# A change to a kernel

A Trainium2 kernel in raw Bass. Each change is traced through the code before it is run; then its result is given, and at the end why.

## The inputs

From the reference program:

~~~python
D_MODEL = 1024
BATCH = 1
SEQ = 512
DEPTH = 2
D_MIX = D_MODEL
SSD_HEADS = 8
SSD_HEAD_DIM = 64
SSD_WIDTH = SSD_HEADS * SSD_HEAD_DIM
SSD_GROUPS = 2
SSD_STATE = 128
SSD_CONV = 4
SSD_CHUNK = 128
SSD_CONV_DIM = SSD_WIDTH + 2 * SSD_GROUPS * SSD_STATE
MLA_HEADS = 4
MLA_Q_LORA = 256
MLA_KV_LORA = 128
MLA_NOPE = 64
MLA_ROPE = 32
MLA_V = 64
MLA_QK = MLA_NOPE + MLA_ROPE
MLA_WIDTH = MLA_HEADS * MLA_V
ROPE_BASE = 10000.0
MOBA_HEADS = 4
MOBA_HEAD_DIM = 64
MOBA_WIDTH = MOBA_HEADS * MOBA_HEAD_DIM
MOBA_BLOCK = 256
MOBA_TOPK = 3
Q_BLOCK = 128
REL_BUCKETS = 32
REL_MAX_DIST = 128
N_EXPERTS = 16
N_EXPERT_GROUPS = 4
EXPERTS_PER_GROUP = N_EXPERTS // N_EXPERT_GROUPS
TOPK_GROUPS = 1
TOPK_EXPERTS = 2
D_EXPERT = 512
EPS = 1e-6
IN_SIZES = (SSD_WIDTH, SSD_CONV_DIM, SSD_HEADS, MLA_Q_LORA, MLA_KV_LORA, MLA_ROPE, MOBA_WIDTH, MOBA_WIDTH, MOBA_WIDTH)
N_IN = sum(IN_SIZES)
kernel_name = "hybrid_ssd_mla_moba_moe_block"
~~~

The reference program's inputs, by name, type and shape:

~~~text
x: float32 [1, 512, 1024]
c: float32 [1, 1024]
ada_w: float32 [2, 1024, 6144]
ada_b: float32 [2, 6144]
norm_mix_g: float32 [2, 1024]
norm_ffn_g: float32 [2, 1024]
w_in: float32 [2, 1024, 2728]
ssd_conv_w: float32 [2, 4, 1024]
ssd_conv_b: float32 [2, 1024]
ssd_dt_bias: float32 [2, 8]
ssd_a_log: float32 [2, 8]
ssd_d: float32 [2, 8]
ssd_norm_g: float32 [2, 512]
mla_q_norm_g: float32 [2, 256]
mla_w_uq: float32 [2, 256, 384]
mla_kv_norm_g: float32 [2, 128]
mla_w_ukv: float32 [2, 128, 512]
mla_q_gain: float32 [2, 96]
mla_k_gain: float32 [2, 96]
mla_out_g: float32 [2, 256]
moba_q_gain: float32 [2, 64]
moba_k_gain: float32 [2, 64]
moba_out_g: float32 [2, 256]
rel_bias: float32 [32, 4]
w_out: float32 [2, 1024, 1024]
router_w: float32 [1024, 16]
router_bias: float32 [16]
moe_w_gate: float32 [2, 16, 1024, 512]
moe_w_up: float32 [2, 16, 1024, 512]
moe_w_down: float32 [2, 16, 512, 1024]
~~~

## The kernel

This version passes the check below. Parts that the changes do not touch are left out, as marked.

~~~python
from contextlib import ExitStack
import numpy as np
import concourse.bass as bass
from concourse import mybir
F32 = mybir.dt.float32
F32R = mybir.dt.float32r
I32 = mybir.dt.int32
ACT = mybir.ActivationFunctionType
ALU = mybir.AluOpType
AX = mybir.AxisListType
P = 128
S, D, DEPTH = 512, 1024, 2
T = S // P
KD = D // P
NH, HP, NST = 8, 64, 128
NIN = 2728
MH, DQ, DN, DR, DV = 4, 96, 64, 32, 64
NE, DE = 16, 512
NOV = 7
NTL = NE + 1
# ... lines 21 to 24 left out
Z0, DT0, CQ0, CKV0, KR0, MQ0, MK0, MV0, NPROJ = 0, 512, 520, 776, 904, 936, 1192, 1448, 1704
C_ID, C_TRI, C_NEG, C_STR, C_ONE, C_MASK = 0, 128, 256, 384, 512, 640
# ... lines 27 to 42 left out
    half = DR // 2
# ... lines 44 to 69 left out
class Counted:
    def __init__(self, eng, sem):
        self.eng, self.sem, self.n = eng, sem, 0
    def __call__(self, ins):
# ... lines 74 to 80 stand in the diff
        address[name] = -(-nc.sbuf_base // 32) * 32
        return ctx.enter_context(nc.sbuf_tensor(name, shape, dt))
    sems = []
    def sem(name):
        sems.append(ctx.enter_context(nc.semaphore(name)))
        return sems[-1]
    x = sb("x", [P, T, D])
    mod = sb("mod", [P, 6 * D])
    gain = sb("gain", [P, D])
    actT = sb("actT", [P, KD, S])
    cst = sb("cst", [P, C_N])
    biasm = sb("biasm", [P, MH, S])
    rw = sb("rw", [P, KD, NE])
    rbias = sb("rbias", [P, NE])
    csil = sb("csil", [P, KD])
    prow = sb("prow", [64, P])
    pcol = sb("pcol", [P, 64])
    hpar = sb("hpar", [P, 3, NH])
# ... lines 99 to 103 left out
    ring = sb("ring", [P, 3, 4096])
# ... lines 105 to 108 left out
    def view(off, *dims, of=work):
        n = int(np.prod(dims))
        v = of[:, off:off + n]
        if len(dims) == 2:
            return v.rearrange("p (a b) -> p a b", a=dims[0])
        if len(dims) == 3:
            return v.rearrange("p (a b c) -> p a b c", a=dims[0], b=dims[1])
        return v
    proj = view(0, T, NPROJ)
# ... lines 118 to 120 left out
    s0 = 10944
# ... lines 122 to 137 left out
    sq = view(s0 + 1536, 1536)
    rtmp = view(s0 + 3584, 4, 320)
# ... lines 140 to 145 stand in the diff
    cqT = actT[:, 0:3, :]
    qrow = actT[:, 3:6, :].rearrange("p a b -> p (a b)").rearrange("p (t n) -> p t n", t=T)
    slots = [ring[:, n, :] for n in range(3)] + [view(4096 * n, 4096) for n in range(3)]
# ... lines 149 to 162 left out
    IN_ORDER = (1, 2, 3, 0, 4, 5)
# ... lines 164 to 171 left out
    u, au, ex, y1, r1, dt, dta = (sv(8 + 32 * k, 32) for k in range(7))
    eac, tend, cd, lny = (sv(264 + 32 * k, 32) for k in range(4))
    cums = sv(740, 64)
    acs, tot = cums[:, 0:32], cums[:, 32:64]
    ealog = sv(392, 8)
    ss_c, rs_c = sv(400, 8), sv(408, 8)
# ... lines 178 to 199 left out
    ps = [ctx.enter_context(nc.psum_tensor(f"ps{n}", [P, 512], F32)) for n in range(8)]
# ... lines 201 to 206 left out
    ones = cst[:, C_ONE:C_ONE + P]
    epsc = cst[:, C_EPS:C_EPS + 1]
    par = sem("small_params_loaded")
    gain_ld = sem("gain_loaded")
    next_ld = [sem(f"next_ada_block{b}_loaded") for b in range(4)]
# ... lines 212 to 217 stand in the diff
    slot_ld = [sem(f"slot{n}_loaded") for n in range(6)]
    vch = sem("vector_step")
# ... lines 220 to 226 stand in the diff
    pcol_sb = sem("params_in_columns")
    xss = sem("x_squares_summed")
    g_used = sem("gain_used")
# ... lines 230 to 237 left out
    silu_dn = sem("conv_silu_done")
    sp_u = sem("dt_abs_done")
    sp_e = sem("dt_exp_done")
    sp_y = sem("dt_one_plus_exp_done")
    sp_l = sem("dt_log_done")
# ... lines 243 to 247 left out
    c_ss = sem("latent_squares_summed")
# ... lines 249 to 272 left out
    qkv_ps = sem("mla_qkv_in_psum")
# ... lines 274 to 307 left out
    xt_ev = sem("expert_tokens_columns_out")
# ... lines 309 to 311 left out
    gu_ps = sem("gate_up_in_psum")
    sil = sem("gate_silu_done")
    hid_dn = sem("hidden_done")
# ... lines 315 to 333 left out
# ... lines 334 to 340 stand in the diff
            if b == 3:
                sp.wait_ge(next_ps, 1)
            src = A["ada_w"][bass.ds(layer, 1), :, 512 * b:512 * b + 512].rearrange("l (k p) n -> p (l k) n", p=P)
            sp.dma_start(slots[where[b]].rearrange("p (k n) -> p k n", k=KD), src).then_inc(next_ld[b], 16)
    def first_ada_bias(sp, layer):
        sp.dma_start(mod[:, 0:2 * D], A["ada_b"][bass.ds(layer, 1), 0:2 * D].broadcast_to([P, 2 * D])).then_inc(next_b, 16)
    def first_ada_sums(pe, where, banks):
        for b, bank in enumerate(banks):
            pe.wait_ge(next_ld[b], 16)
            w = slots[where[b]].rearrange("p (k n) -> p k n", k=KD)
            for k in range(KD):
                mm = pe.matmul(ps[bank][:, :], csil[:, k:k + 1].to_broadcast([P, P]), w[:, k, :],
                               start=k == 0, stop=k == KD - 1)
            mm.then_inc(next_ps, 1)
    def first_ada_out(v, banks):
        v.wait_ge(next_b, 16)
        for b, bank in enumerate(banks):
            v.wait_ge(next_ps, b + 1)
            m_ = mod[:, 512 * b:512 * b + 512]
            v.tensor_tensor(m_, ps[bank][:, :], m_, ALU.add).then_inc(next_ev, 1)
    bias_rows = view(1024, MH, 640)
    with nc.Block() as block:
# ... lines 363 to 398 left out
        def _(a):
            a.wait_ge(acc_ps, 1)
            a.activation(csil[:], ps[5][:, 0:KD], ACT.Silu).then_inc(ach, 1)
            for h in range(MH):
                a.wait_ge(acc_ps, h + 2)
                a.activation(bias_rows[:, h, 0:512], ps[h][:, :], ACT.Copy).then_inc(ach, 1)
# ... lines 405 to 446 stand in the diff
        def at_layer(ap, names="a n"):
            return ap[bass.ds(L, 1)]
# ... lines 449 to 474 stand in the diff
                        (A["mla_q_norm_g"][bass.ds(L, 1)].rearrange("l (f p) -> (l f) p", p=P), 40, 2, P),
                        (A["mla_kv_norm_g"][bass.ds(L, 1)].rearrange("l (f p) -> (l f) p", p=P), 42, 1, P),
                        (A["ssd_norm_g"][bass.ds(L, 1)].rearrange("l (f p) -> (l f) p", p=P), 43, 4, P),
                        (A["mla_out_g"][bass.ds(L, 1)].rearrange("l (f p) -> (l f) p", p=P), 47, 2, P),
                        (A["moba_out_g"][bass.ds(L, 1)].rearrange("l (f p) -> (l f) p", p=P), 49, 2, P),
# ... lines 480 to 505 stand in the diff
                def load_expert(n, j, number):
                    w, k = ((w_gate, KD), (w_up, KD), (w_down, 4))[j]
# ... lines 508 to 521 stand in the diff
# ... lines 522 to 525 left out
                    for j in range(2):
                        sp.wait_ge(gu_ps, 2 * (e - 2) + 1 + j)
                        load_expert(3 * (e % 2) + j, j, number)
                    if e >= 3:
                        sp.wait_ge(y_ps, 2 * (e - 3) + 2)
# ... lines 531 to 544 stand in the diff
                        sp.wait_ge(turn, i + 1)
                        eid = sp.value_load(ctl[0:1, bass.ds(i + 2, 1)], min_val=0, max_val=NE - 1)
                        for j, (w, k) in enumerate(((w_gate, KD), (w_up, KD), (w_down, 4))):
# ... lines 548 to 575 stand in the diff
# ... lines 576 to 590 left out
                for i, b in enumerate(IN_ORDER):
                    wd = in_width[b]
                    w_parts = [in_part(b, half) for half in range(2)]
                    for t in range(T):
                        n = group_no[("in", b, t)]
                        bank_free(n)
                        for k in range(KD):
# ... lines 598 to 601 left out
                            for m, (w_, h_) in enumerate(((hi, hl), (lo, hh), (hi, hh))):
                                first_, last_ = k == 0 and m == 0, k == KD - 1 and m == 2
                                if b in (1, 2):
                                    mm = pe.matmul(ps[n % 2][:, :], w_[:, P * t:P * t + P], h_, start=first_, stop=last_)
# ... lines 606 to 623 stand in the diff
                for c in range(T):
# ... lines 625 to 638 left out
                    for g in range(2):
                        if c > 0:
                            pe.wait_ge(seg_dn, 2 * (c - 1) + g + 1)
                        for h in range(4):
                            col = 8 * c + 4 * g + h
                            pe.matmul(ps[4 + g][:, P * h:P * h + P], ident, negt, start=True, stop=False)
                            mm = pe.matmul(ps[4 + g][:, P * h:P * h + P], dta[:, col:col + 1].to_broadcast([P, P]), tri,
# ... lines 646 to 652 stand in the diff
# ... lines 653 to 658 left out
                    if c > 0:
                        pe.wait_ge(h_dn, c)
                        pe.wait_ge(y_dn, c)
                        for g in range(2):
                            mm = pe.matmul(ps[7][:, 256 * g:256 * g + 256], xbcT[:, 6 + g, cs],
                                           hst[:, 256 * g:256 * g + 256], start=True, stop=True)
# ... lines 665 to 677 stand in the diff
# ... lines 678 to 717 left out
                def pv(n):
# ... lines 719 to 722 left out
                    for k in range(t + 1):
                        v = kv[:, k, 128 * h + DN:128 * h + DN + DV] if h < MH else \
                            proj[:, k, MV0 + HP * (h - MH):MV0 + HP * (h - MH) + HP]
                        mm = pe.matmul(ps[6 + h % 2][:, DV * t:DV * t + DV], pT[:, n % 2, P * k:P * k + P], v,
# ... lines 727 to 736 stand in the diff
# ... lines 737 to 744 left out
# ... lines 745 to 751 stand in the diff
# ... lines 752 to 779 left out
# ... lines 780 to 786 stand in the diff
                        pe.matmul(ps[5][:, NE * t:NE * t + NE], stri if tt == t else ones,
# ... lines 788 to 796 left out
# ... lines 797 to 803 stand in the diff
# ... lines 804 to 850 left out
                with pe.Fori(0, NOV - 1) as i:
                    with pe.If(nov > i + 1):
# ... lines 853 to 871 left out
                        for b in range(2):
                            for k in range(4):
# ... lines 874 to 883 stand in the diff
                def x_squares(after_w_out):
                    for t in range(T):
                        if after_w_out:
                            a.wait_ge(wo_ev, 2 * t + 2)
# ... lines 888 to 911 left out
                a.activation(pcol[:], ps[2][:, 0:64], ACT.Copy).then_inc(pcol_sb, 1)
# ... lines 913 to 915 left out
# ... lines 916 to 921 stand in the diff
                        n = group_no[("in", b, t)]
                        a.wait_ge(acc_ps, n + 1)
# ... lines 924 to 930 left out
                        a.activation(dst, ps[n % 2][:, 0:in_width[b]], ACT.Silu if b == 0 else ACT.Copy
                                     ).then_inc(win_ev, 1)
# ... lines 933 to 954 stand in the diff
                a.activation(eac, acs, ACT.Exp).then_inc(cume, 1)
# ... lines 956 to 961 stand in the diff
# ... lines 962 to 964 left out
                    a.activation(xs[:, c % 2, :], ps[2][:, :], ACT.Copy).then_inc(xs_cp, 1)
# ... lines 966 to 969 left out
                    a.activation(bmcb[:, c % 2, :], ps[3][:, :], ACT.Copy).then_inc(bm_cp, 1)
# ... lines 971 to 976 stand in the diff
                                     accum_out=ss_y[:, 2 * c + g:2 * c + g + 1]).then_inc(ysq, 1)
                for t in range(T):
                    a.wait_ge(qkv_ps, 2 * t + 1)
                    a.activation(qrow[:, t, :], ps[4 + t % 2][:, 0:384], ACT.Copy).then_inc(qkv_ev, 1)
# ... lines 981 to 1082 left out
                with a.Fori(0, NOV - 1) as i:
                    with a.If(nov > i + 1):
# ... lines 1085 to 1091 left out
                        a.activation(hT, ps[4][:, :].rearrange("p (k n) -> p k n", k=4), ACT.Copy).then_inc(ov_he, 1)
            @block.vector
            def _(v):
# ... lines 1095 to 1105 stand in the diff
                        n = 2 * t + b
                        v.wait_ge(acc_ps, group_no[("out", b, t)] + 1)
# ... lines 1108 to 1120 left out
                def in_weights_lo(i):
                    for half in range(2):
                        raw, lo, hi = in_part(IN_ORDER[i], half)
                        v.wait_ge(in_w_hi, 2 * i + half + 1)
                        v.tensor_tensor(lo, raw, hi.bitcast(F32), ALU.subtract).then_inc(in_w_lo, 1)
                def h_rows(base, shift, scale):
# ... lines 1127 to 1133 stand in the diff
                        if base:
# ... lines 1135 to 1147 left out
                in_weights_lo(1)
# ... lines 1149 to 1155 stand in the diff
                    y_ = yt[:, f % 2, :]
                    step(v.tensor_scalar(y_, xbcT[:, f, 3:3 + S], pcol[:, 24 + f:25 + f], pcol[:, 32 + f:33 + f],
                                         ALU.mult, ALU.add))
                    for k in (2, 1, 0):
                        ins = v.scalar_tensor_tensor(y_, xbcT[:, f, k:k + S], pcol[:, 8 * k + f:8 * k + f + 1], y_,
                                                     ALU.mult, ALU.add)
                        if k:
# ... lines 1163 to 1199 stand in the diff
                                    ).then_inc(c_ev, 1)
# ... lines 1201 to 1256 left out
                for c in range(T):
# ... lines 1258 to 1264 stand in the diff
                    step(v.tensor_reduce(ss_h[:, col:col + 16], s_.rearrange("p (a n) -> p a n", a=16), AX.X, ALU.add))
                v.wait_ge(y_dn, 4)
# ... lines 1267 to 1279 stand in the diff
                sq4 = sq[:, 0:T * DR].rearrange("p (t n) -> p t n", t=T)
                step(v.tensor_tensor(sq4, kr, kr, ALU.mult))
# ... lines 1282 to 1288 stand in the diff
                    raw, lo, hi = out_part(b, half)
# ... lines 1290 to 1336 left out
                for n in range(8 * T):
# ... lines 1338 to 1344 left out
                        head_out(h - 1)
# ... lines 1346 to 1352 stand in the diff
                                     bc(rs_y[:, 8:12].unsqueeze(2), T, 256), ALU.mult))
                v.tensor_tensor(proj[:, :, MQ0:MQ0 + 256], proj[:, :, MQ0:MQ0 + 256],
                                bc(rs_y[:, 12:16].unsqueeze(2), T, 256), ALU.mult).then_inc(yn, 1)
                for j in range(KD):
                    v.wait_ge(yc_hi, j + 1)
                    v.scalar_tensor_tensor(yL[:, j, :], ps[2 + j % 4][:, :], pcol[:, 43 + j:44 + j],
# ... lines 1359 to 1364 stand in the diff
# ... lines 1365 to 1400 left out
# ... lines 1401 to 1407 stand in the diff
# ... lines 1408 to 1493 left out
                for t in range(T):
                    v.wait_ge(cg[t], 32)
                    step(v.scalar_tensor_tensor(x[:, t, :], chosen[:, 2 * t, :], w12[:, 0, t:t + 1], x[:, t, :],
# ... lines 1497 to 1504 stand in the diff
                def rstd(dst, src, width, done):
# ... lines 1506 to 1510 left out
                g.wait_ge(h_ps, 2 * T)
# ... lines 1512 to 1520 stand in the diff
                        g.wait_ge(y_dn, c)
                    else:
                        g.wait_ge(h_ps, 2 * T)
# ... lines 1524 to 1529 stand in the diff
# ... lines 1530 to 1603 left out
def kernel(**inputs):
# ... lines 1605 to 1607 left out
    arrays, aps = {}, {}
# ... lines 1609 to 1611 left out
        aps[name] = nc.dram_tensor(f"in_{name}", a.shape, mybir.dt.from_np(a.dtype), kind="ExternalInput").ap()
    cpack, bucket_oh = shape_constants()
    arrays["shape_constants"], arrays["bucket_one_hot"] = cpack, bucket_oh
    cp = nc.dram_tensor("shape_constants", cpack.shape, F32, kind="ExternalInput").ap()
    bo = nc.dram_tensor("bucket_one_hot", bucket_oh.shape, F32, kind="ExternalInput").ap()
    out = nc.dram_tensor("out", (1, S, D), F32, kind="ExternalOutput").ap()
# ... lines 1618 to 1623 stand in the diff
~~~

## The check

Each version is built for the chip and then run in the instruction-level simulator with its race detector on. The run must end, and the outputs must be finite and agree with the reference within bounds. A version can fail by a data race, a semaphore race, a deadlock, NaN or inf, wrong values, a read of memory that it has not written, or a refusal by the build. The simulator fills memory that was never written with NaN and refuses most reads of bytes that still belong to an earlier tile.

## Change 1, to the kernel above

~~~diff
--- before.py
+++ after.py
@@ -74,7 +74,7 @@
         ins.then_inc(self.sem, 1)
         self.n += 1
         self.eng.wait_ge(self.sem, self.n)
-def trunk(nc, A, out, cpack, bucket_oh, relv, hf_rows, y_rows):
+def trunk(nc, A, out, cpack, bucket_oh, relv, hf_rows, y_rows, mod_rows):
     ctx = ExitStack()
     address = {}
     def sb(name, shape, dt=F32):
@@ -140,6 +140,11 @@
     hrow = view(18432, 2, D)
     zeros = view(18688, 512)
     hfrow = view(12288, T, D)
+    ada_half = [ring[:, 0, 2048 * j:2048 * j + 2048].rearrange("p (k n) -> p k n", k=4) for j in range(2)]
+    ada_acc = [gain[:, 512 * j:512 * j + 512] for j in range(2)]
+    yt_sq = view(s0 + 6144, 512)
+    def ada_bias_row(m):
+        return biasm[32 * (m % 4):32 * (m % 4) + 1, m // 4, :]
     def h_row(base, t):
         return hfrow[:, t, :] if base else hrow[:, t % 2, :]
     ws = view(16384, 2, 512)
@@ -212,6 +217,12 @@
     next_b = sem("next_ada_bias_loaded")
     next_ps = sem("next_ada_in_psum")
     next_ev = sem("next_ada_block_out")
+    ada_ld = [sem(f"ada_half{j}_loaded") for j in range(2)]
+    ada_b_ld = sem("ada_bias_rows_loaded")
+    ada_sm = sem("ada_products_added")
+    ada_ps = sem("ada_row_in_psum")
+    ada_row = sem("ada_row_out")
+    row_st = sem("ada_rows_stored")
     modb_ld = sem("mod_bias_loaded")
     bias_ld = sem("attention_bias_loaded")
     zero_wr = sem("further_rows_zeroed")
@@ -220,7 +231,6 @@
     ach = sem("scalar_step")
     gch = sem("gpsimd_step")
     acc_ps = sem("acc_in_psum")
-    ada_ev = sem("ada_block_out")
     win_ev = sem("w_in_block_out")
     wo_ev = sem("w_out_block_out")
     pcol_ps = sem("params_transposed")
@@ -334,7 +344,7 @@
     cdn = sem("token_tile_combined")
     first, last = sems[0].num, sems[-1].num
     assert last - first == len(sems) - 1
-    ADA_AT_START, ADA_AT_END = (0, 1, 2, 0), (3, 0, 1, 3)
+    ADA_AT_START = (0, 1, 2, 0)
     FURTHER = (4, 5, 2)
     def first_ada(sp, layer, where, b0, b1):
         for b in range(b0, b1):
@@ -405,42 +415,40 @@
             a.activation(bias_rows[:, :, 512:640], ps[4][:, :].rearrange("p (h n) -> p h n", h=MH), ACT.Copy
                          ).then_inc(ach, 1)
     nc.all_engine_barrier(sems_to_clear=range(first, last + 1))
-    mixer_loads = [("in", b) for b in IN_ORDER] \
-        + [("ada", 4), ("ada", 5), ("mla", 0)] + [("ada", b) for b in range(6, 11)] \
-        + [("out", 0), ("out", 1), ("ada", 11)]
-    NML = len(mixer_loads)
-    last_load = [max(n for n in range(NML) if (n + 1) % 3 == j) for j in range(3)]
-    load_no = {what: n for n, what in enumerate(mixer_loads)}
+    RING = {("in", b): 1 + i % 2 for i, b in enumerate(IN_ORDER)}
+    RING.update({("mla", 0): 0, ("out", 0): 1, ("out", 1): 2})
+    NADA = 12
+    ADA_AFTER = {5: 0, 7: 1, 10: 2, 11: 3, 13: 4, 14: 5, 17: 6, 18: 7, 21: 8}
+    ADA_ADDS = KD + 1
+    def ada_added(m, half):
+        return ada_sm, ADA_ADDS * m + (KD // 2) * (half + 1)
+    def ada_total_ready(m):
+        return ada_sm, ADA_ADDS * (m + 1)
+    def ada_block(m, layer):
+        return (layer, 4 + m) if m < 8 else ((layer + 1) % DEPTH, m - 8)
     in_width = [min(512, NIN - 512 * b) for b in range(6)]
-    groups = [("in", b, t) for b in IN_ORDER for t in range(T)] \
-        + [("ada", b, 0) for b in range(4, 11)] + [("out", b, t) for t in range(T) for b in range(2)] \
-        + [("ada", 11, 0)]
+    groups = [("in", b, t) for b in IN_ORDER for t in range(T)] + [("out", b, t) for t in range(T) for b in range(2)]
     group_no = {g: n for n, g in enumerate(groups)}
-    def slot_read(n):
-        what, b = mixer_loads[n]
-        if what == "mla":
-            return qkv_ps, 2 * T
+    def read_by_pe(what, b):
         return acc_ps, 1 + max(m for m, g in enumerate(groups) if g[:2] == (what, b))
     w_in_read = max(m for m, g in enumerate(groups) if g[0] == "in") + 1
     def in_part(b, half):
-        n, wd, i = (load_no[("in", b)] + 1) % 3, in_width[b], IN_ORDER.index(b)
+        n, wd, i = RING["in", b], in_width[b], IN_ORDER.index(b)
         cols = slice(4 * wd * half, 4 * wd * (half + 1))
         return slots[n][:, cols], slots_r[n][:, cols], in_hi[2 * (i % 2) + half][:, 0:4 * wd]
     def out_part(b, half):
-        n, cols = (load_no[("out", b)] + 1) % 3, slice(2048 * half, 2048 * (half + 1))
+        n, cols = RING["out", b], slice(2048 * half, 2048 * (half + 1))
         return slots[n][:, cols], slots_r[n][:, cols], out_hi[2 * b + half]
     def out_loaded(b):
-        n = load_no[("out", b)]
-        return slot_ld[(n + 1) % 3], 16 * (n // 3 + 1) + (16 if n % 3 == load_no[("mla", 0)] % 3 else 0)
+        return slot_ld[RING["out", b]], 16 * (len(IN_ORDER) // 2 + 1)
     def in_loaded(b):
-        n = load_no[("in", b)]
-        return slot_ld[(n + 1) % 3], 16 * (n // 3 + 1)
+        return slot_ld[RING["in", b]], 16 * (IN_ORDER.index(b) // 2 + 1)
     def out_before(n, kind):
         return sum(1 for g in groups[:n] if g[0] == kind)
     DQK = [DQ] * MH + [HP] * MH
     o_col = [CQ0 + DV * h for h in range(MH)] + [MQ0 + HP * h for h in range(MH)]
     y_col = [0, 128, 256, 384, CQ0, CQ0 + 128, MQ0, MQ0 + 128]
-    base_ld = [16 * (last_load[j] // 3 + 2) + (16 if (load_no[("mla", 0)] + 1) % 3 == j else 0) for j in range(3)]
+    base_ld = [32 + 16, 64 + 16, 64 + 16]
     def expert_loaded(e, odd, j):
         return slot_ld[3 * odd + j], 8 * (e + 1) if odd else 8 * e + base_ld[j]
     with nc.Fori(0, DEPTH) as L:
@@ -449,26 +457,36 @@
         with nc.Block() as block:
             @block.sync
             def _(sp):
-                def load(what, b, n):
-                    slot = slots[(n + 1) % 3]
-                    if n >= 3:
-                        sp.wait_ge(*slot_read(n - 3))
-                    if what == "ada":
-                        src = A["ada_w"][bass.ds(L, 1), :, 512 * b:512 * b + 512].rearrange("l (k p) n -> p (l k) n", p=P)
-                        dst = slot.rearrange("p (k n) -> p k n", k=KD)
-                    elif what == "in":
-                        w = in_width[b]
+                def load(what, b):
+                    slot, loaded = slots[RING[what, b]], slot_ld[RING[what, b]]
+                    if what == "in":
+                        i, w = IN_ORDER.index(b), in_width[b]
+                        if i >= 2:
+                            sp.wait_ge(*read_by_pe("in", IN_ORDER[i - 2]))
                         src = A["w_in"][bass.ds(L, 1), :, 512 * b:512 * b + w].rearrange("l (k p) n -> p (l k) n", p=P)
                         dst = slot[:, 0:KD * w].rearrange("p (k n) -> p k n", k=KD)
                     elif what == "out":
+                        sp.wait_ge(*read_by_pe("in", IN_ORDER[4 + b]))
                         src = A["w_out"][bass.ds(L, 1), :, 512 * b:512 * b + 512].rearrange("l (k p) n -> p (l k) n", p=P)
                         dst = slot.rearrange("p (k n) -> p k n", k=KD)
                     else:
+                        sp.wait_ge(*ada_added(NADA - 1, 1))
                         src = A["mla_w_uq"][bass.ds(L, 1)].rearrange("l (k p) n -> p (l k) n", p=P)
-                        sp.dma_start(slot[:, 0:768].rearrange("p (k n) -> p k n", k=2), src).then_inc(slot_ld[(n + 1) % 3], 16)
+                        sp.dma_start(slot[:, 0:768].rearrange("p (k n) -> p k n", k=2), src).then_inc(loaded, 16)
                         src = A["mla_w_ukv"][bass.ds(L, 1)].rearrange("l p n -> p (l n)")
                         dst = slot[:, 768:1280]
-                    sp.dma_start(dst, src).then_inc(slot_ld[(n + 1) % 3], 16)
+                    sp.dma_start(dst, src).then_inc(loaded, 16)
+                def load_ada(m):
+                    layer, b = ada_block(m, L)
+                    for half in range(2):
+                        if m:
+                            sp.wait_ge(*ada_added(m - 1, half))
+                        src = A["ada_w"][bass.ds(layer, 1), 512 * half:512 * half + 512, 512 * b:512 * b + 512]
+                        sp.dma_start(ada_half[half], src.rearrange("l (k p) n -> p (l k) n", p=P)).then_inc(ada_ld[half], 16)
+                def load_ada_bias(j):
+                    layer, b = ada_block(4 * j, L)
+                    src = A["ada_b"][bass.ds(layer, 1), 512 * b:512 * b + 2048].rearrange("l (r n) -> (l r) n", r=4)
+                    sp.dma_start(biasm[0:P:32, j, :], src).then_inc(ada_b_ld, 16)
                 sp.wait_ge(pads, 1)
                 rows = [(A["ssd_conv_w"][bass.ds(L, 1)].rearrange("l k (f p) -> (l k f) p", p=P), 0, 32, P),
                         (A["ssd_conv_b"][bass.ds(L, 1)].rearrange("l (f p) -> (l f) p", p=P), 32, 8, P),
@@ -480,26 +498,39 @@
                         (A["mla_q_gain"][bass.ds(L, 1)], 51, 1, DQ), (A["mla_k_gain"][bass.ds(L, 1)], 52, 1, DQ),
                         (A["moba_q_gain"][bass.ds(L, 1)], 53, 1, HP), (A["moba_k_gain"][bass.ds(L, 1)], 54, 1, HP)]
                 sp.dma_start(gain[:], A["norm_mix_g"][bass.ds(L, 1)].broadcast_to([P, D])).then_inc(gain_ld, 16)
-                load(*mixer_loads[0], 0)
+                load("in", IN_ORDER[0])
                 for src, r0, nr, w in rows:
                     sp.dma_start(prow[r0:r0 + nr, 0:w], src).then_inc(par, 16)
                 for n, name in enumerate(("ssd_dt_bias", "ssd_a_log", "ssd_d")):
                     sp.dma_start(hpar[:, n, :], A[name][bass.ds(L, 1)].broadcast_to([P, NH])).then_inc(par, 16)
-                load(*mixer_loads[1], 1)
-                load(*mixer_loads[2], 2)
-                for n, (what, b) in enumerate(mixer_loads):
-                    if n == load_no[("mla", 0)]:
-                        sp.wait_ge(acc_ps, w_in_read)
-                        sp.dma_start(mod[:, 2 * D:], A["ada_b"][bass.ds(L, 1), 2 * D:].broadcast_to([P, 4 * D])
-                                     ).then_inc(modb_ld, 16)
-                        src = bass.AP(tensor=relv.tensor, offset=relv.offset + P - 1,
-                                      ap=[[MH * 640 - 1, P], [640, MH], [1, S]])
-                        sp.dma_start(biasm[:], src).then_inc(bias_ld, 16)
-                    if n >= 3:
-                        load(what, b, n)
-                    if n == load_no[("mla", 0)]:
-                        sp.wait_ge(g_used, 1)
-                        sp.dma_start(gain[:], A["norm_ffn_g"][bass.ds(L, 1)].broadcast_to([P, D])).then_inc(gain_ld, 16)
+                load("in", IN_ORDER[1])
+                for j in range(3):
+                    load_ada_bias(j)
+                load_ada(0)
+                load("in", IN_ORDER[2])
+                load_ada(1)
+                load_ada(2)
+                load("in", IN_ORDER[3])
+                for m in (3, 4, 5):
+                    load_ada(m)
+                load("in", IN_ORDER[4])
+                for m in (6, 7, 8):
+                    load_ada(m)
+                load("in", IN_ORDER[5])
+                for m in (9, 10, 11):
+                    load_ada(m)
+                load("mla", 0)
+                load("out", 0)
+                load("out", 1)
+                sp.wait_ge(acc_ps, w_in_read)
+                sp.wait_ge(row_st, 32)
+                sp.dma_start(mod[:, 2 * D:], mod_rows[bass.ds(L, 1), 2 * D:].broadcast_to([P, 4 * D])).then_inc(modb_ld, 16)
+                sp.wait_ge(ada_ps, NADA)
+                sp.dma_start(gain[:], A["norm_ffn_g"][bass.ds(L, 1)].broadcast_to([P, D])).then_inc(gain_ld, 16)
+                sp.wait_ge(row_st, 48)
+                src = bass.AP(tensor=relv.tensor, offset=relv.offset + P - 1,
+                              ap=[[MH * 640 - 1, P], [640, MH], [1, S]])
+                sp.dma_start(biasm[:], src).then_inc(bias_ld, 16)
                 w_gate = A["moe_w_gate"].rearrange("l e (k p) n -> (l e) p k n", p=P)
                 w_up = A["moe_w_up"].rearrange("l e (k p) n -> (l e) p k n", p=P)
                 w_down = A["moe_w_down"].rearrange("l e (k p) n -> (l e) p k n", p=P)
@@ -508,14 +539,15 @@
                     sp.dma_start(slots[n].rearrange("p (k n) -> p k n", k=k),
                                  w[bass.ds(L * NE + number, 1)].rearrange("o p k n -> p (o k) n")
                                  ).then_inc(slot_ld[n], 16)
-                for j in range(2):
-                    sp.wait_ge(*slot_read(last_load[j]))
-                    load_expert(j, j, 0)
+                sp.wait_ge(qkv_ps, 2 * T)
+                load_expert(0, 0, 0)
+                sp.wait_ge(*read_by_pe("out", 0))
+                load_expert(1, 1, 0)
                 sp.wait_ge(wo_ev, 8)
                 sp.wait_ge(xss, 2 * T)
                 for j in range(3):
                     load_expert(3 + j, j, 1)
-                sp.wait_ge(*slot_read(last_load[2]))
+                sp.wait_ge(*read_by_pe("out", 1))
                 load_expert(2, 2, 0)
                 for e in range(2, NTL):
                     if e == NE:
@@ -531,14 +563,8 @@
                         load_expert(3 * ((e - 1) % 2) + 2, 2, e - 1)
                 sp.wait_ge(y_ps, 2 * (NTL - 3) + 2)
                 load_expert(2, 2, number)
-                with sp.If(L < DEPTH - 1):
-                    sp.wait_ge(gu_ps, 2 * (NTL - 2) + 1)
-                    first_ada(sp, (L + 1) % DEPTH, ADA_AT_END, 0, 1)
-                    sp.wait_ge(gu_ps, 2 * (NTL - 1) + 1)
-                    first_ada(sp, (L + 1) % DEPTH, ADA_AT_END, 1, 2)
-                    sp.wait_ge(gu_ps, 2 * NTL)
-                    first_ada(sp, (L + 1) % DEPTH, ADA_AT_END, 2, 3)
-                    first_ada_bias(sp, (L + 1) % DEPTH)
+                sp.wait_ge(gu_ps, 2 * NTL)
+                sp.dma_start(mod[:, 0:2 * D], mod_rows[bass.ds(L + 1, 1), 0:2 * D].broadcast_to([P, 2 * D])).then_inc(next_b, 16)
                 nov = sp.value_load(ctl[0:1, 0:1], min_val=0, max_val=NOV)
                 with sp.Fori(0, NOV - 1) as i:
                     with sp.If(nov > i + 1):
@@ -548,28 +574,18 @@
                             sp.dma_start(slots[FURTHER[j]].rearrange("p (k n) -> p k n", k=k),
                                          w[bass.ds(L * NE + eid, 1)].rearrange("o p k n -> p (o k) n")
                                          ).then_inc(ov_w, 16)
-                with sp.If(L < DEPTH - 1):
-                    first_ada(sp, (L + 1) % DEPTH, ADA_AT_END, 3, 4)
+                sp.wait_ge(next_b, 16)
             @block.tensor
             def _(pe):
-                def slot_of(what, b):
-                    n = load_no[(what, b)]
-                    extra = 16 if n % 3 == load_no[("mla", 0)] % 3 and n >= load_no[("mla", 0)] else 0
-                    pe.wait_ge(slot_ld[(n + 1) % 3], 16 * (n // 3 + 1) + extra)
-                    return slots[(n + 1) % 3]
                 def bank_free(n):
                     if n >= 2:
                         kind = groups[n - 2][0]
-                        pe.wait_ge({"ada": ada_ev, "in": win_ev, "out": wo_ev}[kind], out_before(n - 1, kind))
-                def ada(b):
-                    n = group_no[("ada", b, 0)]
-                    w = slot_of("ada", b).rearrange("p (k n) -> p k n", k=KD)
-                    bank_free(n)
-                    for k in range(KD):
-                        mm = pe.matmul(ps[n % 2][:, :], csil[:, k:k + 1].to_broadcast([P, P]), w[:, k, :],
-                                       start=k == 0, stop=k == KD - 1)
-                        if k == KD - 1:
-                            mm.then_inc(acc_ps, 1)
+                        pe.wait_ge({"in": win_ev, "out": wo_ev}[kind], out_before(n - 1, kind))
+                def ada_total(m):
+                    pe.wait_ge(*ada_total_ready(m))
+                    if m >= 2:
+                        pe.wait_ge(ada_row, m - 1)
+                    pe.matmul(ps[6 + m % 2][:, :], ones, ada_acc[m % 2], start=True, stop=True).then_inc(ada_ps, 1)
                 def to_columns(base, behind=None):
                     for t in range(T):
                         pe.wait_ge(hrow_dn, base + t + 1)
@@ -606,18 +622,20 @@
                                 else:
                                     mm = pe.matmul(ps[n % 2][:, 0:wd], h_[:, P * t:P * t + P], w_, start=first_, stop=last_)
                         mm.then_inc(acc_ps, 1)
-                ada(4)
-                ada(5)
+                        if n in ADA_AFTER:
+                            ada_total(ADA_AFTER[n])
                 pe.wait_ge(pcol_sb, 1)
                 pe.wait_ge(dta_dn, 1)
                 pe.matmul(ps[2][:, 0:32], tri, dta, start=True, stop=True)
                 pe.matmul(ps[2][:, 32:64], ones, dta, start=True, stop=True).then_inc(cum_ps, 1)
+                ada_total(9)
                 pe.wait_ge(c_nm, 1)
                 for j in range(3):
                     for t in range(T):
                         tr = pe.transpose(ps[3 + j][:, P * t:P * t + P],
                                           proj[:, t, CQ0 + P * j:CQ0 + P * j + P], ident)
                     tr.then_inc(c_ps, 1)
+                ada_total(10)
                 pe.wait_ge(cume, 3)
                 pe.wait_ge(c_ev, 3)
                 pe.wait_ge(silu_dn, 8)
@@ -646,7 +664,8 @@
                                            start=False, stop=True)
                         mm.then_inc(dec_ps, 1)
                     if c == 0:
-                        pe.wait_ge(ada_ev, 2)
+                        ada_total(11)
+                        pe.wait_ge(win_ev, 24)
                     if c < T - 1:
                         pe.wait_ge(bm_cp, c + 1)
                         pe.wait_ge(xde_dn, c + 1)
@@ -665,13 +684,16 @@
                         mm.then_inc(yo_ps, 1)
                     pe.wait_ge(m_dn, 2 * c + 2)
                     pe.wait_ge(xde_dn, c + 1)
+                    if c == 0:
+                        pe.wait_ge(ada_row, NADA)
                     for g in range(2):
                         for h in range(4):
                             hh = 4 * g + h
                             mm = pe.matmul(ps[6][:, HP * hh:HP * hh + HP], mt[:, g, P * h:P * h + P],
                                            xdt[:, c % 2, HP * hh:HP * hh + HP], start=True, stop=True)
                     mm.then_inc(yd_ps, 1)
-                w = slot_of("mla", 0)
+                pe.wait_ge(slot_ld[RING["mla", 0]], 32)
+                w = slots[RING["mla", 0]]
                 wq = w[:, 0:768].rearrange("p (k n) -> p k n", k=2)
                 wkv = w[:, 768:1280]
                 pe.wait_ge(y_dn, 4)
@@ -727,10 +749,7 @@
                                        start=k == 0, stop=k == t)
                     mm.then_inc(pv_ps, 1)
                 pe.wait_ge(h_dn, 3)
-                for b in range(6, 10):
-                    ada(b)
                 pe.wait_ge(qkv_ev, 2 * T)
-                pe.wait_ge(ada_ev, 6)
                 turn_qk(0)
                 scores(0)
                 scores(1)
@@ -745,7 +764,6 @@
                 pv(8 * T - 1)
                 pe.wait_ge(q_sb, 8)
                 pe.wait_ge(k_sb, 8)
-                ada(10)
                 pe.wait_ge(yn, 1)
                 for j in range(KD):
                     if j >= 4:
@@ -780,7 +798,6 @@
                 for t in range(T):
                     tr = pe.transpose(ps[5][:, NE * t:NE * t + NE], rt_cols[:, P * t:P * t + P], cst[0:NE, C_ID:C_ID + NE])
                 tr.then_inc(rt_rows, 1)
-                ada(11)
                 pe.wait_ge(both_dn, 1)
                 for t in range(T):
                     for tt in range(t + 1):
@@ -797,7 +814,6 @@
                 for m in range(2 * T):
                     mm = pe.matmul(ps[3][:, 0:NT], row_oh[:, m, :], tile_tok[:, m, :], start=m == 0, stop=m == 2 * T - 1)
                 mm.then_inc(tab_ps, 1)
-                pe.wait_ge(ada_ev, 8)
                 pe.wait_ge(pos_dn, 2)
                 def turn_x(e, odd):
                     pe.wait_ge(gat[odd], 8 * (e + 1) if odd else 8 * (e + 2))
@@ -874,10 +890,6 @@
                                 mm = pe.matmul(ps[6 + b][:, :], hT[:, k, :], w[:, k, 512 * b:512 * b + 512],
                                                start=k == 0, stop=k == 3)
                         mm.then_inc(ov_yp, 1)
-                with pe.If(L < DEPTH - 1):
-                    pe.wait_ge(hid_dn, NTL)
-                    pe.wait_ge(xt_ev, 2 * NTL)
-                    first_ada_sums(pe, ADA_AT_END, (5, 0, 1, 2))
             @block.scalar
             def _(a):
                 step = Counted(a, ach)
@@ -916,6 +928,25 @@
                 def conv_silu(f):
                     a.wait_ge(conv_dn, f + 1)
                     a.activation(xbcT[:, f, 3:3 + S], yt[:, f % 2, :], ACT.Silu).then_inc(silu_dn, 1)
+                def ada_row_out(m):
+                    a.wait_ge(ada_ps, m + 1)
+                    p0 = 32 * (m % 4)
+                    a.activation(ada_bias_row(m), ps[6 + m % 2][p0:p0 + 1, :], ACT.Copy).then_inc(ada_row, 1)
+                def dt_exp():
+                    a.wait_ge(sp_u, 1)
+                    a.activation(ex, au, ACT.Exp, scale=-1.0).then_inc(sp_e, 1)
+                    a.wait_ge(par, 14 * 16)
+                    a.activation(ealog, hpar[:, 1, :], ACT.Exp).then_inc(sp_e, 1)
+                def latent_squares():
+                    a.wait_ge(win_ev, 12)
+                    a.wait_ge(silu_dn, 8)
+                    for t in range(T):
+                        if t:
+                            a.wait_ge(c_ss, 2 * t)
+                        a.activation(yt_sq[:, 0:256], proj[:, t, CQ0:CQ0 + 256], ACT.Square, accum_out=ss_c[:, t:t + 1]
+                                     ).then_inc(c_ss, 1)
+                        a.activation(yt_sq[:, 256:384], proj[:, t, CKV0:CKV0 + 128], ACT.Square,
+                                     accum_out=ss_c[:, 4 + t:5 + t]).then_inc(c_ss, 1)
                 m = 0
                 for i, b in enumerate(IN_ORDER):
                     for t in range(T):
@@ -933,22 +964,16 @@
                         if 1 <= m <= 8:
                             conv_silu(m - 1)
                         m += 1
+                        if n in ADA_AFTER:
+                            ada_row_out(ADA_AFTER[n])
+                        if n == 15:
+                            dt_exp()
+                            latent_squares()
+                        if n == 18:
+                            a.wait_ge(sp_y, 1)
+                            a.activation(lny, y1, ACT.Ln).then_inc(sp_l, 1)
                     if i + 2 < len(IN_ORDER):
                         in_weights_hi(i + 2)
-                a.wait_ge(sp_u, 1)
-                a.activation(ex, au, ACT.Exp, scale=-1.0).then_inc(sp_e, 1)
-                a.wait_ge(par, 14 * 16)
-                a.activation(ealog, hpar[:, 1, :], ACT.Exp).then_inc(sp_e, 1)
-                a.wait_ge(sp_y, 1)
-                a.activation(lny, y1, ACT.Ln).then_inc(sp_l, 1)
-                a.wait_ge(win_ev, 24)
-                for t in range(T):
-                    if t:
-                        a.wait_ge(c_ss, 2 * t)
-                    a.activation(sq[:, 0:256], proj[:, t, CQ0:CQ0 + 256], ACT.Square, accum_out=ss_c[:, t:t + 1]
-                                 ).then_inc(c_ss, 1)
-                    a.activation(sq[:, 256:384], proj[:, t, CKV0:CKV0 + 128], ACT.Square, accum_out=ss_c[:, 4 + t:5 + t]
-                                 ).then_inc(c_ss, 1)
                 a.wait_ge(cum_ps, 1)
                 a.activation(cums, ps[2][:, 0:64], ACT.Copy).then_inc(cum_sb, 1)
                 a.wait_ge(cum_sb, 1)
@@ -956,6 +981,8 @@
                 a.activation(cd, tot, ACT.Exp).then_inc(cume, 1)
                 a.wait_ge(tend_d, 1)
                 a.activation(tend, tend, ACT.Exp).then_inc(cume, 1)
+                ada_row_out(9)
+                ada_row_out(10)
                 a.wait_ge(c_ss, 2 * T)
                 for c in range(T):
                     a.wait_ge(xs_ps, c + 1)
@@ -971,6 +998,8 @@
                     for g in range(2):
                         a.wait_ge(seg_dn, 2 * c + g + 1)
                         a.activation(seg[:, g, :], seg[:, g, :], ACT.Exp).then_inc(seg_ex, 1)
+                    if c == 0:
+                        ada_row_out(11)
                     a.wait_ge(y_dn, c + 1)
                     for g in range(2):
                         a.activation(xde[:, c % 2, 256 * g:256 * g + 256], proj[:, c, 256 * g:256 * g + 256], ACT.Square,
@@ -1095,11 +1124,23 @@
                 step = Counted(v, vch)
                 def bc(ap, *shape):
                     return ap.to_broadcast([P, *shape])
-                def ada_out(b):
-                    n = group_no[("ada", b, 0)]
-                    v.wait_ge(acc_ps, n + 1)
-                    m_ = mod[:, 512 * b:512 * b + 512]
-                    v.tensor_tensor(m_, ps[n % 2][:, :], m_, ALU.add).then_inc(ada_ev, 1)
+                add = Counted(v, ada_sm)
+                def ada_sum(m):
+                    acc, p0 = ada_acc[m % 2], 32 * (m % 4)
+                    if m >= 2:
+                        v.wait_ge(ada_ps, m - 1)
+                    for k in range(KD):
+                        if k % 4 == 0:
+                            v.wait_ge(ada_ld[k // 4], 16 * (m + 1))
+                        w = ada_half[k // 4][:, k % 4, :]
+                        if k:
+                            add(v.scalar_tensor_tensor(acc, w, csil[:, k:k + 1], acc, ALU.mult, ALU.add))
+                        else:
+                            add(v.tensor_scalar(acc, w, csil[:, 0:1], None, ALU.mult))
+                    if m % 4 == 0:
+                        v.wait_ge(ada_b_ld, 16 * (m // 4 + 1))
+                    v.tensor_tensor(acc[p0:p0 + 1, :], acc[p0:p0 + 1, :], ada_bias_row(m), ALU.add).then_inc(ada_sm, 1)
+                    add.n += 1
                 v.memset(prow[:], 0.0).then_inc(pads, 1)
                 def w_out_add(t):
                     for b in range(2 if t < T else 0):
@@ -1127,7 +1168,7 @@
                     g_ = mod[:, D * scale:D * scale + D]
                     v.wait_ge(gain_ld, 16 + (16 if base else 0))
                     if base:
-                        v.wait_ge(ada_ev, 7)
+                        v.wait_ge(modb_ld, 16)
                     v.scalar_tensor_tensor(g_, g_, 1.0, gain[:], ALU.add, ALU.mult).then_inc(g_used, 1)
                     v.wait_ge(g_used, 2 if base else 1)
                     for t in range(T):
@@ -1149,7 +1190,7 @@
                 v.wait_ge(pcol_sb, 1)
                 v.memset(xbcT[:, :, 0:3], 0.0).then_inc(pads, 1)
                 v.wait_ge(pads, 2)
-                for f in range(8):
+                def conv(f):
                     v.wait_ge(win_ev, f + 1)
                     if f >= 2:
                         v.wait_ge(silu_dn, f - 1)
@@ -1163,37 +1204,54 @@
                             step(ins)
                         else:
                             ins.then_inc(conv_dn, 1)
-                    if f % 4 == 3:
-                        in_weights_lo(2 + f // 4)
+                conv(0)
+                conv(1)
+                ada_sum(0)
+                conv(2)
+                conv(3)
+                conv(4)
+                ada_sum(1)
+                in_weights_lo(2)
+                conv(5)
+                conv(6)
+                conv(7)
+                ada_sum(2)
+                ada_sum(3)
+                in_weights_lo(3)
+                ada_sum(4)
+                ada_sum(5)
                 in_weights_lo(4)
-                in_weights_lo(5)
                 v.wait_ge(par, 14 * 16)
                 v.wait_ge(win_ev, 12)
                 u3 = u.rearrange("p (t h) -> p t h", t=T)
                 step(v.tensor_tensor(u3, proj[:, :, DT0:DT0 + NH], bc(hpar[:, 0:1, :], T, NH), ALU.add))
                 v.scalar_tensor_tensor(au, u, -1.0, u, ALU.mult, ALU.max).then_inc(sp_u, 1)
+                ada_sum(6)
+                ada_sum(7)
                 v.wait_ge(sp_e, 1)
                 v.tensor_scalar(y1, ex, 1.0, None, ALU.add).then_inc(sp_y, 1)
                 v.wait_ge(sp_y, 1)
                 step(v.scalar_tensor_tensor(r1, y1, -1.0, ex, ALU.add, ALU.subtract))
                 step(v.reciprocal(tend, y1))
                 step(v.tensor_tensor(r1, r1, tend, ALU.mult))
+                in_weights_lo(5)
+                ada_sum(8)
                 v.wait_ge(sp_l, 1)
                 step(v.tensor_tensor(lny, lny, r1, ALU.subtract))
                 step(v.scalar_tensor_tensor(dt, u, 0.0, lny, ALU.max, ALU.add))
                 v.wait_ge(sp_e, 2)
                 v.scalar_tensor_tensor(dta.rearrange("p (t h) -> p t h", t=T), dt.rearrange("p (t h) -> p t h", t=T),
                                        -1.0, bc(ealog.unsqueeze(1), T, NH), ALU.mult, ALU.mult).then_inc(dta_dn, 1)
-                v.wait_ge(modb_ld, 16)
-                ada_out(4)
-                ada_out(5)
                 v.wait_ge(crs, 2)
                 step(v.tensor_tensor(proj[:, :, CQ0:CQ0 + 256], proj[:, :, CQ0:CQ0 + 256],
                                      bc(rs_c[:, 0:4].unsqueeze(2), T, 256), ALU.mult))
                 v.tensor_tensor(proj[:, :, CKV0:CKV0 + 128], proj[:, :, CKV0:CKV0 + 128],
                                 bc(rs_c[:, 4:8].unsqueeze(2), T, 128), ALU.mult).then_inc(c_nm, 1)
+                ada_sum(9)
+                ada_sum(10)
                 v.wait_ge(cum_sb, 1)
                 v.tensor_tensor(tend, tot, acs, ALU.subtract).then_inc(tend_d, 1)
+                ada_sum(11)
                 for j in range(3):
                     v.wait_ge(c_ps, j + 1)
                     v.tensor_scalar(cqT[:, j, :], ps[3 + j][:, :], pcol[:, 40 + j:41 + j], None, ALU.mult
@@ -1258,7 +1316,6 @@
                     for g in range(2):
                         y_ = proj[:, c, 256 * g:256 * g + 256]
                         step(v.tensor_scalar(y_, y_, rs_y[:, 2 * c + g:2 * c + g + 1], None, ALU.mult))
-                ada_out(6)
                 def squares(src, width, col):
                     s_ = sq[:, 0:T * width]
                     step(v.tensor_tensor(s_.rearrange("p (t n) -> p t n", t=T), src, src, ALU.mult))
@@ -1267,13 +1324,11 @@
                 v.wait_ge(ysq, 8)
                 squares(proj[:, :, MQ0:MQ0 + 256], 256, 32)
                 squares(proj[:, :, MK0:MK0 + 256], 256, 48)
-                ada_out(7)
                 v.wait_ge(qkv_ev, 2 * T)
                 kno = kv.rearrange("p t (h n) -> p t h n", h=MH)[:, :, :, 0:DN]
                 sq3 = sq[:, 0:T * 256].rearrange("p (t h n) -> p t h n", t=T, h=MH)
                 step(v.tensor_tensor(sq3, kno, kno, ALU.mult))
                 step(v.tensor_reduce(ss_h[:, 16:32], sq[:, 0:T * 256].rearrange("p (a n) -> p a n", a=16), AX.X, ALU.add))
-                ada_out(8)
                 v.wait_ge(kr_dn, 1)
                 squares(qrow, 384, 0)
                 kr = proj[:, :, KR0:KR0 + DR]
@@ -1282,7 +1337,6 @@
                 step(v.tensor_reduce(ss_kr, sq4, AX.X, ALU.add))
                 ssk = ss_h[:, 16:32].rearrange("p (t h) -> p t h", t=T)
                 v.tensor_tensor(ssk, ssk, bc(ss_kr.unsqueeze(2), T, MH), ALU.add).then_inc(hss, 1)
-                ada_out(9)
                 v.wait_ge(hrs, 1)
                 def out_weights_lo(b, half):
                     v.wait_ge(out_w_hi, 2 * b + half + 1)
@@ -1346,7 +1400,6 @@
                     if n in (26, 30):
                         out_weights_lo(0, (n - 26) // 4)
                 head_out(7)
-                ada_out(10)
                 v.wait_ge(yrs, 2)
                 v.wait_ge(o_dn, 8)
                 step(v.tensor_tensor(proj[:, :, CQ0:CQ0 + 256], proj[:, :, CQ0:CQ0 + 256],
@@ -1359,6 +1412,7 @@
                                            actT_r[:, j, :].bitcast(F32), ALU.mult, ALU.subtract).then_inc(yc_ev, 1)
                 out_weights_lo(1, 0)
                 out_weights_lo(1, 1)
+                v.wait_ge(modb_ld, 16)
                 w_out_add(0)
                 h_rows(T, 3, 4)
                 def weights_lo(e, odd, parts):
@@ -1401,7 +1455,6 @@
                 step(v.scalar_tensor_tensor(mb, oh1, 100 * NEG, mb, ALU.mult, ALU.add))
                 first_max(oh2, mb, NE, C_REV16, eqw)
                 v.tensor_tensor(both, oh1, oh2, ALU.add).then_inc(both_dn, 1)
-                ada_out(11)
                 def of_choice(dst, src):
                     step(v.tensor_tensor(oh_v, oh12, bc(src.unsqueeze(1), 2, T * NE), ALU.mult))
                     return v.tensor_reduce(dst.rearrange("p a t -> p (a t)"),
@@ -1497,8 +1550,6 @@
                                                 ALU.mult, ALU.add))
                     v.scalar_tensor_tensor(x[:, t, :], chosen[:, 2 * t + 1, :], w12[:, 1, t:t + 1], x[:, t, :],
                                            ALU.mult, ALU.add).then_inc(cdn, 1)
-                with v.If(L < DEPTH - 1):
-                    first_ada_out(v, (5, 0, 1, 2))
             @block.gpsimd
             def _(g):
                 step = Counted(g, gch)
@@ -1512,9 +1563,16 @@
                 step(g.memset(zeros, 0.0))
                 y3_ = y_rows.rearrange("(p n) d -> p n d", n=NT)[:, NE:NT, :].rearrange("p n (b m) -> p (n b) m", b=2)
                 g.dma_start(y3_, zeros.unsqueeze(1).to_broadcast([P, 2 * (NT - NE), 512])).then_inc(zero_wr, 16)
+                def store_ada_rows(j):
+                    layer, b = (L, 4 + 4 * j) if j < 2 else (L + 1, 0)
+                    g.wait_ge(ada_row, 4 * (j + 1))
+                    dst = mod_rows[bass.ds(layer, 1), 512 * b:512 * b + 2048].rearrange("l (r n) -> (l r) n", r=4)
+                    g.dma_start(dst, biasm[0:P:32, j, :]).then_inc(row_st, 16)
+                store_ada_rows(0)
                 g.wait_ge(c_ss, 2 * T)
                 rstd(rs_c[:, 0:4], ss_c[:, 0:4], 256, crs)
                 rstd(rs_c[:, 4:8], ss_c[:, 4:8], 128, crs)
+                store_ada_rows(1)
                 for c in range(T):
                     g.wait_ge(xs_cp, c + 1)
                     if c > 0:
@@ -1524,6 +1582,7 @@
                         g.wait_ge(par, 14 * 16)
                     g.tensor_tensor(xd.rearrange("p (h n) -> p h n", h=NH), xs[:, c % 2, :].rearrange("p (h n) -> p h n", h=NH),
                                     hpar[:, 2, :].unsqueeze(2).to_broadcast([P, NH, HP]), ALU.mult).then_inc(xd_dn, 1)
+                store_ada_rows(2)
                 g.wait_ge(ysq, 8)
                 rstd(rs_y[:, 0:8], ss_y[:, 0:8], 256, yrs)
                 cos = cst[:, C_COS:C_COS + 64].rearrange("p (t n) -> p t n", t=T)
@@ -1618,6 +1677,7 @@
     relv = nc.dram_tensor("bias_by_distance", (P, MH, 640), F32, kind="Internal").ap()
     hf_rows = nc.dram_tensor("ffn_rows", (S, D), F32, kind="Internal").ap()
     y_rows = nc.dram_tensor("expert_rows", (P * NT, D), F32, kind="Internal").ap()
-    trunk(nc, aps, out, cp, bo, relv, hf_rows, y_rows)
+    mod_rows = nc.dram_tensor("modulation_rows", (DEPTH + 1, 6 * D), F32, kind="Internal").ap()
+    trunk(nc, aps, out, cp, bo, relv, hf_rows, y_rows, mod_rows)
     r = _run(nc, [arrays], core_ids=[0])
     return r.results[0]["out"]
~~~

### Trace

1. The hunks, in order.
 - `trunk` gains `mod_rows`, a DRAM tensor of DEPTH+1 rows.
 - New views: `ada_half` (two halves of ring slot 0), `ada_acc` (two halves of `gain`), `yt_sq`, and `ada_bias_row(m)` (partition 32*(m%4), row m//4 of `biasm`).
 - New semaphores: `ada_ld[2]`, `ada_b_ld`, `ada_sm`, `ada_ps`, `ada_row`, `row_st`. `ada_ev` is removed.
 - Ring tables: w_in uses slots 1 and 2, mla slot 0, w_out slots 1 and 2; `base_ld` is now 48, 80, 80.
 - sync: a new load order, bias rows, half-block loads, `mod` read back from `mod_rows`, and a tail read of row L+1.
 - tensor: `ada_total(m)` into bank 6+m%2; the old `ada(b)` and the tail sums are gone.
 - scalar: `ada_row_out`; `dt_exp`, `latent_squares` and the Ln move into the w_in loop.
 - vector: `ada_sum(m)` between the convolution and dt steps; `ada_out` is removed.
 - gpsimd: three `store_ada_rows(j)`.

2. Ring counts. Slot 1 receives in blocks i=0,2,4 (16, 32, 48), out 0 (64) and expert 0's up weights (80). `out_loaded` gives 16*(3+1)=64 and `base_ld[1]` gives 80. Slot 0 receives mla twice (32), then the gate (48), matching 32+16. Slot 2 mirrors slot 1. Each w_in or w_out refill of slots 1 and 2 waits for `read_by_pe` of the block two earlier. These close.

3. Half-block loads. Counts on `ada_sm` are 9 per block: eight by `add`, one by the bias add followed by `add.n += 1`. `ada_added(m-1, half)` is 9(m-1)+4 or 9(m-1)+8. For m=1, half 0 waits for 4 and half 1 for 8, after the products that read those halves. The last, m=11, waits for 94 and 98. Vector waits `ada_ld[h]` at 16(m+1), and load m+1 of a half cannot be issued until vector has passed that wait. At most one DMA per `ada_ld` semaphore is in flight, so this closes.

4. Arithmetic. Each accumulator holds sum over k of w*csil per partition; the bias is added on one partition, and `ones` sums 128 partitions, so it enters once. For m=6, p0=64, row 1, block 10: the bias load j=1 starts at block 8 and r=2 lands at partition 64. Blocks 4 to 11 go to row L; blocks 0 to 3 go to row L+1. Row L+1=2 exists in the three-row tensor. The values agree.

5. Accumulator reuse. Does `ada_acc` trample `gain`? `h_rows` waits `g_used`, and `ada_sum(0)` comes later on vector. Reuse for m>=2 waits `ada_ps` m-1, which is total m-2. The ffn gain load waits `ada_ps` 12. Closed.

6. Banks 6 and 7. `ada_total(m)` waits `ada_row` m-1, which is row m-2 evacuated. The first later printed use of bank 6 (`yd_ps`) waits `ada_row` 12. Bank 7's printed use needs c>0, later still. Banks used on the left-out lines cannot be seen.

7. Can the new interleaving deadlock?
 - Middle trip, scalar at n=15 waits `sp_u`. Vector first needs `in_weights_lo(4)`, whose high part scalar made after n=11, and `ada_sum(5)`, which needs total 3 at n=11.
 - Scalar's `in_weights_hi(5)` needs input block 5, and sync must first issue halves 6 to 8, needing `ada_sum(7)`. That needs `ada_ps` 6, total 5 at n=14. All precede.
 - At n=18 `sp_y` follows `ada_sum(7)` and `sp_e` 1.
 - Totals 9, 10 and 11 need `ada_row` 8, 9 and 10. Rows 7 and 8 leave at n=18 and 21, and row 9 leaves after `tend_d`. `ada_sum(11)` needs total 9, which has no later dependency.
 No cycle appears.

8. Bias rows. Sync issues, with no wait between them:
 `for j in range(3): load_ada_bias(j)`
 each ending `.then_inc(ada_b_ld, 16)`. Vector waits `v.wait_ge(ada_b_ld, 16 * (m // 4 + 1))`: 16 at m=0, 32 at m=4, 48 at m=8. Is the 16 at m=0 met only by load 0? All three DMAs can be in flight together. Page "DMA: Bandwidth & Descriptors" of the Trainium skill says that completion is not FIFO per issuing engine, and that when DMAs in flight share a semaphore an intermediate count can be filled by the other's increments. Load 1 or 2, or partial counts of several, can meet 16 in place of load 0. Could another wait cover load 0? No earlier wait of vector is on `ada_b_ld`, and sync itself never waits on it. Nothing before `acc[p0:p0+1, :] + ada_bias_row(0)` orders the three increments on `ada_b_ld`. The same holds for 32 with load 2 outstanding. Only 48 is exact. This suspicion stays open as a fault.

9. Row stores. gpsimd issues `store_ada_rows(0)`, (1), (2), all on `row_st`, with no wait on `row_st` on that engine. Sync waits `row_st` 32 for stores 0 and 1 before reading `mod_rows[L, 2D:]`. Store 2 is held by `ada_row` 12 and the xd loop, not by store 1's completion. So 32 can in form be met by store 2 and one other; timing makes it less likely than step 8, but no edge forbids it. The later 48 is a full total and is sound for row L+1 and for overwriting `biasm`.

10. Remaining places. The row evacuation reads PSUM on the same start partition it writes in `biasm`, a legal scalar-engine move. The bias DMA names partitions 0, 32, 64 and 96 through dim 0. The tail load of `mod[:, 0:2*D]` waits `gu_ps` 2*NTL, and sync waits `next_b` 16 before leaving. `yt_sq` waits `silu_dn` 8, but its neighbours are on left-out lines. `h_rows(T, 3, 4)` waits `modb_ld` 16. These close as far as printed.

11. Weighing. Arithmetic, ring counts and progress hold. The first fault met is the wait for 16 on `ada_b_ld` with three increments of 16 outstanding; the `row_st` 32 wait is second and of the same kind. Under a detector these are waits that different increments can meet. The values would probably be right on a lucky order, so the forecast is a report of a semaphore race, with a pass left possible if the detector treats one queue's completions as ordered.

Verdict before the run: it fails with a semaphore race (chance of passing: 27 in 100).

### Result

The version failed with a semaphore race.

~~~text
SemaphoreRace: DVE (I-4720) waits for semaphore $111 ada_bias_rows_loaded >= 16, which can be met by SP (I-264) (incremented it to 16) and also by SP (I-278) (incremented it to 48): on hardware the wait may pass after either.
~~~

## Trying a fix

Step 8 found it: the three bias loads from SP share $111 ada_bias_rows_loaded, so vector's wait for 16 can be met by another's increment, the one to 48 included. Each load must be issued after the previous wait. Step 9's `row_st` wait for 32 needs the same ordering.

~~~diff
--- before.py
+++ after.py
@@ -505,10 +505,10 @@
                     sp.dma_start(hpar[:, n, :], A[name][bass.ds(L, 1)].broadcast_to([P, NH])).then_inc(par, 16)
                 load("in", IN_ORDER[1])
-                for j in range(3):
-                    load_ada_bias(j)
+                load_ada_bias(0)
                 load_ada(0)
                 load("in", IN_ORDER[2])
                 load_ada(1)
                 load_ada(2)
+                load_ada_bias(1)
                 load("in", IN_ORDER[3])
                 for m in (3, 4, 5):
@@ -517,4 +517,5 @@
                 for m in (6, 7, 8):
                     load_ada(m)
+                load_ada_bias(2)
                 load("in", IN_ORDER[5])
                 for m in (9, 10, 11):
@@ -1583,4 +1584,5 @@
                     g.tensor_tensor(xd.rearrange("p (h n) -> p h n", h=NH), xs[:, c % 2, :].rearrange("p (h n) -> p h n", h=NH),
                                     hpar[:, 2, :].unsqueeze(2).to_broadcast([P, NH, HP]), ALU.mult).then_inc(xd_dn, 1)
+                g.wait_ge(row_st, 32)
                 store_ada_rows(2)
                 g.wait_ge(ysq, 8)
~~~

`load_ada(2)` waits for 13 and 17 on `ada_sm`, past the 9 that follows vector's wait for 16. `load_ada(8)` waits for 67 and 71, past the 45 that follows the wait for 32. Both later bias loads precede the sums that need them, so no cycle arises. Store 2 now follows stores 0 and 1. No semaphore is added. The main risk is a hidden second fault in left-out uses of banks 6 and 7 or of `yt_sq`. Chance of passing: 72 in 100.

The patched version passed the check.

The run confirms that the patched version passes, though it was not run on a chip. The patch cures the fault. It gives up the overlap of the three bias loads, and GPSIMD now waits for stores 0 and 1 before store 2 and the work behind it. "Each load must be issued after the previous wait" is too strong: a first wait for 48, or one semaphore per load, would also do. The `row_st` hunk does not give "the same ordering" either: it puts store 2 after the increments that the wait for 32 counts, not after that wait, and this is enough. No run tested the `row_st` hunk alone.

## Why change 1 failed

The rule comes from the message and the Trainium skill's page "DMA: Bandwidth & Descriptors": completion is not FIFO per issuing engine, so a wait must name a count that the intended increments alone can reach, unless the others are ordered after them or after the wait. Before the change one DMA brought the bias for `mod[:, 2 * D:]`, and 16 was the full total of `modb_ld`. No chip run shows a stale bias row in the modulation.

The trace in hindsight. Steps 3 and 8 decided it. Step 8 found the shared semaphore, and step 3's counts on `ada_sm` are what the patched version uses to place the later bias loads. The first result settles the doubt for 16; its message does not name the wait for 32.

Step 9 named a second suspect, `sp.wait_ge(row_st, 32)`, met by store 2 and one other. No message reports it, but the patched version closes it with `g.wait_ge(row_st, 32)` before store 2. Steps 6 and 10 left banks and the `yt_sq` neighbours to left-out lines; the patched version's pass shows no fault there.

To carry over. When a change issues several DMAs on one semaphore with no wait between them, check every intermediate threshold: wait for the full total, give each DMA its own semaphore, or order each later DMA after the wait that must not count it or after the increments that this wait counts.
